# A change to a kernel

A Trainium2 kernel in raw Bass. Each change is traced through the code before it is run; then its result is given, and at the end why.

## The inputs

From the reference program:

~~~python
D_MODEL = 1024
BATCH = 1
SEQ = 1024
DEPTH = 1
DEC_BATCH = 8
DEC_SEQ = 4
PAST_LEN = 2048
PAGE_SIZE = 128
ATT_HEADS = 8
ATT_HEAD_DIM = 64
KV_HEADS = 2
ATT_GROUP = ATT_HEADS // KV_HEADS
ATT_WIDTH = ATT_HEADS * ATT_HEAD_DIM
ROPE_THETA = 500000.0
ATT_ROPE_DIMS = ATT_HEAD_DIM // 4
IDX_HEADS = 8
IDX_DIM = 64
IDX_ROPE_DIMS = IDX_DIM // 4
TOPK_MAX = 256
Q_BLOCK = 128
RET_HEADS = 4
RET_HEAD_DIM = 128
RET_WIDTH = RET_HEADS * RET_HEAD_DIM
RET_ROPE_THETA = 10000.0
RET_CHUNK = 128
MIX_WIDTH = ATT_WIDTH + RET_WIDTH
PEER_HEADS = 8
PEER_NKEYS = 128
PEER_EXPERTS = PEER_NKEYS * PEER_NKEYS
PEER_KEY_DIM = 128
PEER_HALF = PEER_KEY_DIM // 2
PEER_TOPK = 16
PEER_BLOCK = 128
NORM_EPS = 1e-6
GN_EPS = 1e-6
IN_SPLITS = (ATT_WIDTH, KV_HEADS * ATT_HEAD_DIM, KV_HEADS * ATT_HEAD_DIM,
             IDX_HEADS * IDX_DIM, IDX_DIM, IDX_HEADS,
             RET_WIDTH, RET_WIDTH, RET_WIDTH, RET_WIDTH)
IN_WIDTH = sum(IN_SPLITS)
F32 = jnp.float32
def setup_inputs(seed: int = 0) -> dict:
    key = jax.random.key(seed)
    ks = jax.random.split(key, 20)
    n_pages = PAST_LEN // PAGE_SIZE
    n_used = DEC_BATCH * n_pages
    n_phys = n_used + (n_used + 3) // 4
    perm = jax.random.permutation(ks[0], n_phys)[:n_used]
    page_table = perm.reshape(DEC_BATCH, n_pages).astype(jnp.int32)
    nrm = jax.random.normal
    return {
        'x_prompt': nrm(ks[1], (BATCH, SEQ, D_MODEL), F32),
        'x_sample': nrm(ks[2], (DEC_BATCH, DEC_SEQ, D_MODEL), F32),
        'cache_k': nrm(ks[3], (DEPTH, n_phys, PAGE_SIZE, KV_HEADS, ATT_HEAD_DIM), F32),
        'cache_v': nrm(ks[4], (DEPTH, n_phys, PAGE_SIZE, KV_HEADS, ATT_HEAD_DIM), F32),
        'cache_idx_k': nrm(ks[5], (DEPTH, n_phys, PAGE_SIZE, IDX_DIM), F32),
        'state_ret': nrm(ks[6], (DEPTH, DEC_BATCH, RET_HEADS, RET_HEAD_DIM, RET_HEAD_DIM), F32),
        'page_table': page_table,
        'norm_attn_w': 1.0 + 0.02 * nrm(ks[7], (DEPTH, D_MODEL), F32),
        'w_in': nrm(ks[8], (DEPTH, D_MODEL, IN_WIDTH), F32) * D_MODEL ** -0.5,
        'ret_gn_w': 1.0 + 0.02 * nrm(ks[9], (DEPTH, RET_WIDTH), F32),
        'w_out': nrm(ks[10], (DEPTH, MIX_WIDTH, D_MODEL), F32) * MIX_WIDTH ** -0.5,
        'norm_ffn_w': 1.0 + 0.02 * nrm(ks[11], (DEPTH, D_MODEL), F32),
        'peer_w_q': nrm(ks[12], (DEPTH, D_MODEL, PEER_HEADS * PEER_KEY_DIM), F32) * D_MODEL ** -0.5,
        'peer_sub_keys_1': nrm(ks[13], (DEPTH, PEER_NKEYS, PEER_HALF), F32) * PEER_HALF ** -0.5,
        'peer_sub_keys_2': nrm(ks[14], (DEPTH, PEER_NKEYS, PEER_HALF), F32) * PEER_HALF ** -0.5,
        'peer_u': nrm(ks[15], (DEPTH, PEER_EXPERTS, D_MODEL), F32) * D_MODEL ** -0.5,
        'peer_v': nrm(ks[16], (DEPTH, PEER_EXPERTS, D_MODEL), F32) * PEER_HEADS ** -0.5,
        'final_norm_w': 1.0 + 0.02 * nrm(ks[17], (D_MODEL,), F32),
    }
def setup_inputs(seed=0):
    import zlib
    import numpy as np
    out = dict(_drawn_inputs(seed))
    spreads = {}
    factors = {'ret_gn_w': 8.938, 'final_norm_w': 23.421, 'norm_ffn_w': 10.518, 'cache_k': 2.831}
    for name, (base, spread) in spreads.items():
        noise = np.random.default_rng([zlib.crc32(name.encode()), seed]).standard_normal(out[name].shape)
        drawn = base * np.exp(spread * noise) if base else spread * noise
        out[name] = jnp.asarray(drawn.astype(out[name].dtype))
    for name, factor in factors.items():
        out[name] = (out[name] * factor).astype(out[name].dtype)
    return out
~~~

## The kernel

This version passes the check below. Parts that the changes do not touch are left out, as marked.

~~~python
from contextlib import ExitStack
import numpy as np
import concourse.bass as bass
from concourse import mybir
F32 = mybir.dt.float32
I32 = mybir.dt.int32
U32 = mybir.dt.uint32
ALU = mybir.AluOpType
ACT = mybir.ActivationFunctionType
AX = mybir.AxisListType
P = 128
D = 1024
KC = D // P
SEQ = 1024
NB, NT = 8, 4
NS = NB * NT
PAST = 2048
PAGE = 128
TILES = SEQ // P
# ... lines 20 to 24 left out
HCS = 5
HA, HD, KVH = 8, 64, 2
HI = 8
HR, RD = 4, 128
QA, KA, VA, QI, KI, WI, QR, KR, VR, GR = 0, 512, 640, 768, 1280, 1344, 1352, 1864, 2376, 2888
INW = 3400
# ... lines 31 to 33 left out
PH, PK, NKEY, EXPERTS = 8, 16, 128, 128 * 128
SLOTS = PH * PK
CAND = PK + (PK - 1) * PK // 2
RING = 8
PAIR = 2
# ... lines 39 to 44 left out
HALF = P // 2
SL = PAST + NS
LOGG = [float(np.log1p(-(2.0 ** (-5.0 - h)))) for h in range(HR)]
def constants():
# ... lines 49 to 88 left out
    same = (tok[:, None] // NT == tok[None, :] // NT) & (tok[None, :] <= tok[:, None])
# ... lines 90 to 93 left out
    rows = np.arange(P) % NS // NT
# ... lines 95 to 98 left out
def claims(what, t, part):
# ... lines 100 to 135 left out
        names += [("sKT", b, c)] * (c < 4) + [("slog", b, c - 1)] * (c > 0)
    elif what == "smask":
        names.append(("smask",) + part)
    elif what == "sprobs":
        names.append(("spT",) + part)
# ... lines 141 to 147 stand in the diff
        names += [("wffn", t, j) for j in range(2)]
    elif what == "frow":
        names += [("wfin", t, j) for j in range(2)]
    return names
def freed_later(name):
    kind = name[0]
    if kind == "decayed":
        return ("decayed" if name[1] < TILES else "sdecayed", name[1], 0)
    if kind == "state":
        return ("carried", name[1], 0)
    if kind == "logit":
        return ("soften", name[1], name[2])
    if kind == "sstate":
        return ("sstated", TILES, name[1])
    if kind == "wiT":
        return ("swiT", name[1], 0)
    if kind == "snsum":
        return ("splace", name[1], 0)
    if kind == "smask":
# ... lines 167 to 177 left out
    for what, t, part in schedule:
        if what in ("hold", "sret"):
# ... lines 180 to 194 left out
class Step:
    def __init__(self, what, t, part, on="", cost=0.0, after=0, lag=1.2):
        self.entry = (what, t, part)
        self.on, self.cost, self.after, self.lag = on, cost, after, lag
# ... lines 199 to 202 left out
        steps = [Step("load", t, 0, "", 0, 1, 8.0)]
# ... lines 204 to 224 left out
        steps = [Step("load", t, 0, "", 0, 1, 12.0), Step("sheads", t, 0, "P", 3.0, 1, 2.5), Step("spad", t, 0, "D", 4.0, 2, 0.3),
                 Step("sdecay", t, 0, "P", 1.2, 2), Step("sdecayed", t, 0, "D", 4.5, 1, 0.3), Step("sret", t, 0, "P", 10.0, 1, 0.5)]
# ... lines 227 to 255 left out
def back_steps(t):
    n = heads_of(t)
    steps = [Step("resid", t, 0, "", 0, 0, 4.0)]
    for j in range(CHUNKS):
        if j == CHUNKS - 1:
            steps.append(Step("wrow", t, 0, "P", 2.0))
# ... lines 262 to 268 stand in the diff
    steps += [Step("cand", t, 0, "D", 1.7 * n / PH, 0, 0.3)]
    steps += [Step("best", t, i, "D", 3.5, 0, 0.3) for i in range(n // 2)]
    steps += [Step("gexp", t, 0)]
    steps += [Step("pick", t, i, "D", (1.6, 2.3, 2.3, 2.3, 2.3, 2.3, 2.3, 1.6)[i] * n / PH, 0, 0.3) for i in range(8)]
    return steps
def project_steps():
    steps, late = [], None
    for n in range(PIECES):
        for t in range(FIRST, TILES + 1):
            steps.append(Step("piece", t, n, "P", 3.5 if n != 5 else 1.7, 0, 0.7))
            if late:
                steps.append(Step("rotate", late[0], late[1], "D", 2.2 if 6 <= late[1] < ROTATED else 1.4 if late[1] < 6 else 0.0, 2, 0.3))
                if late[1] in (2, 5):
                    steps.append(Step("keep", late[0], late[1], "P", 0.4, 1, 0.6))
            late = (t, n)
    return steps + [Step("rotate", late[0], late[1], "D", 0.0, 1, 5.0)]
def units(t):
    return (SLOTS if t < TILES else SLOTS * NS // P) // PAIR
# ... lines 287 to 290 left out
        self.steps, self.at, self.ends = steps, 0, [0.0]
# ... lines 292 to 306 left out
PERIOD, LEAD, LAST, ROW, LATENCY, NEAR = 400.0, 150.0, 1.3, 2.62, 3.4, 0.4
def make_schedule():
    s = [("rows", 0, 0), ("rows", 1, 0)]
    for n in range(PIECES):
        s.append(("piece", 0, n))
        if n - 1 in (2, 5):
            s.append(("keep", 1, n - 1))
        s.append(("piece", 1, n))
        s.append(("rotate", 1, n))
        if n in (2, 5):
            s.append(("keep", 0, n))
        if n + 2 <= TILES:
            s.append(("rows", n + 2, 0))
    claimed = [name for entry in s for name in claims(*entry)]
    listed = set(s)
    clock = {"P": 0.0, "D": 0.0}
    fronts = [Stream(front_steps(t), (t - 2) * PERIOD - LEAD, PERIOD if t < TILES else LAST * PERIOD) for t in range(TILES + 1)]
    backs = [Stream(back_steps(t), (t - 1) * PERIOD, 0.9 * PERIOD) for t in range(TILES + 1)]
    front = back = 0
    project, projected = Stream(project_steps(), 1e5, PERIOD), []
# ... lines 327 to 333 stand in the diff
        n0 = SLOTS * t + PAIR * k
        if any(n >= 0 and n not in summed for n in range(n0 - 4, n0 - 4 + PAIR)):
            return None
        free = max(chosen[t], projected[0]) + LATENCY
        for n in range(SLOTS * t + PAIR * k - RING, SLOTS * t + PAIR * (k + 1) - RING):
# ... lines 339 to 345 stand in the diff
        if back <= TILES:
            yield "back", backs[back]
        if not projected:
            yield "project", project
# ... lines 350 to 352 left out
    def candidates():
        for kind, stream in heads():
# ... lines 355 to 363 left out
            if what == "load" and t:
                if t > 1 and not projected:
                    continue
                ready = max(ready, mixed[t - 1], projected[0] if t > 1 else 0.0)
            if what == "resid":
                if t not in mixed or (t and t - 1 not in seeded) or (t >= 2 and t - 2 not in finished):
# ... lines 370 to 380 stand in the diff
        t, k = pair
        if t in chosen and t not in seeded:
            yield "P", kept.get(t - 1, 0.0), -1e9, "seed"
        if t in seeded and (t, k) in weighed:
            yield "P", weighed[t, k] + 1.0, t * PERIOD + PERIOD * k / units(0), "sums"
        t = len(finished)
        if t in kept and (t + 1 in seeded or t == TILES):
            if t in rowed:
                yield "D", rowed[t], -1e8, "finish"
            elif not blocked(("frow", t, 0)):
                yield "P", kept[t] - 2.0, -1e8, "frow"
    while len(finished) <= TILES:
        choice = list(candidates())
        free = [c for c in choice if not c[0]]
        if free:
            on, start, _, kind = free[0]
        else:
            first = {o: min([max(clock[o], c[1]) for c in choice if c[0] == o], default=1e18) for o in clock}
            on = min(clock, key=first.get)
            near = [c for c in choice if c[0] == on and max(clock[on], c[1]) <= first[on] + NEAR]
            _, start, _, kind = min(near, key=lambda c: c[2])
            start = max(clock[on], start)
        if kind in ("front", "back", "project"):
            stream = project if kind == "project" else fronts[front] if kind == "front" else backs[back]
# ... lines 405 to 407 left out
            listed.add(e.entry)
            claimed += claims(*e.entry)
            if on:
                clock[on] = start + e.cost
            end = start + e.cost + e.lag
            stream.advance(end)
            if what == "keys":
# ... lines 415 to 422 stand in the diff
                front += 1
# ... lines 424 to 433 stand in the diff
            claimed += claims("frow", t, 0)
            clock["P"] = start + 2.0
            rowed[t] = clock["P"] + 0.3
        elif kind == "unit":
            t, k = dot
            s.append(("unit", t, k))
            rows_at = arrival(t, k)
            clock["D"] = start + PAIR * 1.32
            weighed[t, k] = clock["D"] + 1.2
            dot = (t, k + 1) if k + 1 < units(t) else (t + 1, 0)
        elif kind == "seed":
            s.append(("seed", pair[0], 0))
            clock["P"] = seeded[pair[0]] = start + 1.8
        elif kind == "sums":
            t, k = pair
            s.append(("sums", t, k))
            clock["P"] = start + PAIR * (1.0 if t < TILES else 1.75)
            for n in range(SLOTS * t + PAIR * k, SLOTS * t + PAIR * (k + 1)):
# ... lines 452 to 463 left out
def build(nc, x_p, x_s, cache_k, cache_v, cache_ik, state_in, pages, w_in, w_out, w_q, sk, uv,
# ... lines 465 to 481 left out
    def rows(t):
        return P if t < TILES else NS
    def x_of(t):
        return x_p[t * P:(t + 1) * P, :] if t < TILES else x_s
    with ExitStack() as ctx:
        def sb(name, shape, dt=F32):
            return ctx.enter_context(nc.sbuf_tensor(name, shape, dt))
        def sem(name):
            return ctx.enter_context(nc.semaphore(name))
        h_dram = nc.dram_tensor("h_scratch", (SEQ + NS, INW), F32, kind="Internal").ap()
        a_dram = nc.dram_tensor("a_scratch", (NB * HA * NT, HD), F32, kind="Internal").ap()
        weights = sb("weights", [P, 128 * 256])
        main = sb("main", [P, 344])
        dec = sb("dec", [P, 1024])
        keysT = sb("keysT", [P, 256])
        state = sb("state", [P, HR, RD])
        kv = sb("kv", [P, 2048 + SL])
        Hb = sb("Hb", [P, INW])
# ... lines 500 to 507 stand in the diff
        rt = sb("rt", [P, 2, P])
        colw = sb("colw", [P, 28])
        tiny = sb("tiny", [P, 64])
        nmx = sb("nmx", [P, 8])
        rs = sb("rs", [P, 8])
        rx = sb("rx", [P, TILES + 1])
        tinya = sb("tinya", [P, 4])
        tinyb = sb("tinyb", [P, 4])
        hv = sb("hv", [P, 8])
        gl = sb("gl", [P, 8])
        coef = sb("coef", [P, 8])
        xa = [weights[:, 12288 + 1024 * i:12288 + 1024 * (i + 1)] for i in range(2)]
        wch = [weights[:, 16384 + 2048 * i:16384 + 2048 * (i + 1)] for i in range(3)]
        xT = [mid[:].rearrange("p a n -> p (a n)").rearrange("p (k n) -> p k n", k=KC)]
        xT += [weights[:, 21504 + 1024 * t:21504 + 1024 * (t + 1)].rearrange("p (k n) -> p k n", k=KC) for t in range(1, TILES)]
        xT.append(weights[:, 29696:29952].rearrange("p (k n) -> p k n", k=KC))
# ... lines 524 to 528 left out
        nT = weights[:, 11264:12288].rearrange("p (k n) -> p k n", k=KC)
# ... lines 530 to 540 left out
        ident = main[:, 0:128]
# ... lines 542 to 557 left out
        S = spare[:, 2048:2048 + SL]
# ... lines 559 to 580 left out
        free = [sem(f"free{i}") for i in range(6)]
# ... lines 582 to 585 left out
        def claim(name):
            b, u = where(name)
            if u:
                nc.tensor.wait_ge(free[b], u)
            return psum[b]
        def fill(ins, name):
            ins.then_inc(full[where(name)[0]], 1)
        def filled(eng, name):
            b, u = where(name)
            eng.wait_ge(full[b], u + 1)
            return psum[b]
        def release(ins, name):
            ins.then_inc(free[where(name)[0]], 1)
        def released(eng, name):
            b, u = where(name)
            eng.wait_ge(free[b], u + 1)
        copied = released
# ... lines 603 to 630 left out
        chosen = sem("chosen")
# ... lines 632 to 634 left out
        packed = sem("packed")
        seeded = sem("seeded")
        row_in = [sem(f"row_in{i}") for i in range(RING)]
        row_used = sem("row_used")
        hval_ready = sem("hval_ready")
# ... lines 640 to 668 left out
        def _(sp):
            def store(dst, src):
                sp.dma_start(dst, src).then_inc(stored, 16)
                NSTORE[0] += 1
            def load_x(t):
# ... lines 674 to 676 left out
                sp.dma_start(xa[t % 2][0:rows(t), :], x_of(t)).then_inc(x_in[t % 2], 16)
            def load_piece(j):
# ... lines 679 to 682 left out
                sp.dma_start(wch[j % 3][:, 0:KC * w], w_in[:, KC * c0:KC * (c0 + w)]).then_inc(wch_in[j % 3], 16)
            def piece_out(t, n):
# ... lines 685 to 687 left out
                src, done = hc[k % HCS], hc_out[k % HCS]
# ... lines 689 to 692 left out
                sp.dma_start(h_dram[t * P:t * P + R, c0:c0 + w], src[0:R, 0:w]).then_inc(done, 16)
                ko, vo, io = (k_p, v_p, ik_p) if t < TILES else (k_s, v_s, ik_s)
                o0 = t * P if t < TILES else 0
                if n == 2:
                    sp.dma_start(ko[o0:o0 + R, :], src[0:R, 0:128]).then_inc(done, 16)
                    sp.dma_start(vo[o0:o0 + R, :], src[0:R, 128:256]).then_inc(done, 16)
                elif n == 5:
                    sp.dma_start(io[o0:o0 + R, :], src[0:R, 0:64]).then_inc(done, 16)
# ... lines 701 to 711 left out
            for what, t, part in schedule:
# ... lines 713 to 716 left out
                elif what == "piece":
                    if t == 0:
# ... lines 719 to 724 left out
                        if part == PIECES - 1:
# ... lines 726 to 732 left out
                            for dst, c0, w in ((k_p, KA, 128), (v_p, VA, 128), (ik_p, KI, 64)):
                                sp.dma_start(dst[0:P, :], Hb[:, c0:c0 + w]).then_inc(first_out, 16)
# ... lines 735 to 739 left out
                elif what == "load":
                    if t:
# ... lines 742 to 751 left out
                        sp.dma_start(Hb[0:R, :], h_dram[t * P:t * P + R, :]).then_inc(h_in, 16)
# ... lines 753 to 768 left out
                elif what == "sout":
                    g = part
                    sp.wait_ge(so_ready, g + 1)
                    for bb in range(4):
                        for c in range(KVH):
                            r0 = ((4 * g + bb) * HA + 4 * c) * NT
                            p0 = 32 * bb + 16 * c
                            sp.dma_start(a_dram[r0:r0 + 16, :], so[p0:p0 + 16, g, c * HD:(c + 1) * HD]).then_inc(so_out, 16)
# ... lines 777 to 779 left out
                    for b in range(NB):
                        dst = Hb[4 * b:4 * b + 4, 0:512].rearrange("p (g c d) -> p g c d", c=KVH, d=HD)
                        for c in range(KVH):
                            src = a_dram[b * 32 + 16 * c:b * 32 + 16 * (c + 1), :].rearrange("(g t) d -> t g d", t=NT)
                            sp.dma_start(dst[:, :, c, :], src).then_inc(att_in, 16)
                elif what == "resid":
                    if t:
                        sp.wait_ge(seeded, t)
                    sp.dma_start(h1[0:R, :], x_of(t)).then_inc(residual_in, 16)
# ... lines 789 to 795 left out
                        load_wout(i + 4)
                elif what == "pick" and part == 7 and t < TILES:
                    sp.wait_ge(chosen, t + 1)
                    load_wout(CHUNKS * (t + 1) + 2)
# ... lines 800 to 814 stand in the diff
            sp.wait_ge(y_out, 16 * (TILES + 1))
            sp.wait_ge(stored, 16 * NSTORE[0])
            sp.wait_ge(states_out, 16)
        @block.tensor
        def _(pe):
            def turn_rows(t, part):
                R = rows(t)
# ... lines 822 to 824 left out
                for g in range(2):
                    b = claim(("xT", t, g))
                    for k in range(4):
                        c = (4 * g + k) * P
                        mm = nc.tensor.transpose(b[:, k * R:(k + 1) * R], xa[t % 2][0:R, c:c + P], ident[0:R, 0:R])
                    fill(mm, ("xT", t, g))
            def piece(t, n):
                R = rows(t)
                j = n if t < FIRST else PIECES + n
                w = COLS[n][1]
                copied(pe, ("xT", t, 1))
                pe.wait_ge(wch_in[j % 3], 16 * (j // 3 + 1))
                b = claim(("proj", t, n))
                for k in range(KC):
                    mm = nc.tensor.matmul(b[0:R, 0:w], xT[t][:, k, 0:R], wch[j % 3][:, k * w:(k + 1) * w],
                                          start=(k == 0), stop=(k == KC - 1))
                fill(mm, ("proj", t, n))
            def keep_keys(t, n):
# ... lines 843 to 849 stand in the diff
                b = claim(("keysT", t, n))
                fill(nc.tensor.transpose(b[:, 0:R], src, ident[0:R, 0:R]), ("keysT", t, n))
            def turn(t, part):
                pe.wait_ge(h_in, 16 * (t + 1))
                name = TURNED[part]
                c0 = (QI, QA, QR, KR)[part]
                b = claim((name, t))
                for g in range(4):
                    mm = nc.tensor.transpose(b[:, g * P:(g + 1) * P], Hb[:, c0 + g * P:c0 + (g + 1) * P], ident)
                fill(mm, (name, t))
            def decay(t, part):
                copied(pe, ("qrT", t))
                copied(pe, ("krT", t))
                b = claim(("decayed", t))
                for h in range(HR):
                    mm = nc.tensor.matmul(b[:, h * P:(h + 1) * P], krT[:, h, :], qrT[:, h, :], start=True, stop=True)
                fill(mm, ("decayed", t))
# ... lines 867 to 939 left out
            def out(t, j):
# ... lines 941 to 946 left out
                for k in (k2, k2 + 1):
                    mm = nc.tensor.matmul(b[0:R, :], mixT[:, k, 0:R], wout_sb[i % 4][:, 512 * (k - k2):512 * (k - k2 + 1)],
                                          start=(k == 0), stop=(k == KC - 1))
                if j % 4 == 3:
                    fill(mm, ("out", t, n))
                else:
                    mm.then_inc(out_used, 1)
            def weight_rows(t, what, c0):
                for j in range(2):
                    b = claim((what, t, j))
                    for k in range(4):
                        col = colw[:, c0 + 4 * j + k:c0 + 4 * j + k + 1]
                        mm = nc.tensor.matmul(b[:, k * P:(k + 1) * P], col.broadcast_to((P, P)), ident, start=True, stop=True)
                    fill(mm, (what, t, j))
            def ffn_row(t, part):
                weight_rows(t, "wffn", 12)
            def final_row(t, part):
                weight_rows(t, "wfin", 20)
# ... lines 965 to 980 stand in the diff
                for h in (2 * i, 2 * i + 1):
                    for k in range(KC):
                        mm = nc.tensor.matmul(b[:, (h % 4) * R:(h % 4 + 1) * R], wq_sb[:, k, h * P:(h + 1) * P], nT[:, k, 0:R],
                                              start=(k == 0), stop=(k == KC - 1))
                if i % 2:
                    fill(mm, ("peerq", t, g))
            def match_keys(t, n):
                R = rows(t)
                copied(pe, ("peerq", t, 1))
                b = claim(("keys", t, n))
# ... lines 991 to 1011 left out
            def sums(t, k):
                W = HALF if t < TILES else NS
                n0 = SLOTS * t + PAIR * k
                pe.wait_ge(diag_ready, n0 + PAIR)
# ... lines 1016 to 1177 left out
        def _(dve):
# ... lines 1179 to 1210 left out
            def rotate(h, c0, n, hd, half, cos, sin, R):
# ... lines 1212 to 1221 left out
                return V.tensor_tensor(x2, x2, s1, ALU.add)
            def turn_piece(h, c, t, n):
                R, r = rows(t), rot[t]
# ... lines 1225 to 1227 left out
                    ins = rotate(h, c, KVH, HD, 8, r[:, 0:8], r[:, 8:16], R)
                    if t < TILES:
                        link(ins)
                        ins = V.tensor_copy(vall[:, t, :], h[:, c + 128:c + 256])
                    return ins
# ... lines 1233 to 1239 stand in the diff
                if t:
                    return
                if n == 0:
                    dve.wait_ge(rot_in, 32)
                if n < ROTATED:
                    copied(dve, ("proj", 0, n))
                    ins = turn_piece(Hb, COLS[n][0], 0, n)
# ... lines 1247 to 1251 left out
                elif n == PIECES - 1:
                    copied(dve, ("proj", 0, n))
                    V.memset(tiny[0:1, 39:40], 0.0).then_inc(h_in, 16)
# ... lines 1255 to 1295 left out
            def carried(t, part):
                b = filled(dve, ("state", t))
                for h in range(HR):
                    ins = V.scalar_tensor_tensor(state[:, h, :], state[:, h, :], float(np.exp(LOGG[h] * P)),
# ... lines 1300 to 1304 left out
                V.memset(tiny[0:1, 37:38], 0.0).then_inc(state_ready, 1)
            def scored(t, part):
# ... lines 1307 to 1314 left out
                else:
                    V.scalar_tensor_tensor(d, mid[:, m % 2, 0:w], wi, d, ALU.mult, ALU.add).then_inc(relu_used, 1)
# ... lines 1317 to 1335 left out
            def soften(t, h):
# ... lines 1337 to 1347 left out
                if nch == 2:
                    V.tensor_scalar(nmx[:, h:h + 1], tiny[:, 48:49], tiny[:, 49:50], -HD ** -0.5, ALU.max, ALU.mult).then_inc(logits_ready, 1)
                else:
                    V.tensor_scalar(nmx[:, h:h + 1], tiny[:, 48:49], -HD ** -0.5, None, ALU.mult).then_inc(logits_ready, 1)
                dve.wait_ge(logits_ready, 8 * t + h + 1)
            def mixed(t, part):
                dve.wait_ge(probs_ready, 8 * (t + 1))
                link(V.reciprocal(tiny[:, 50:58], rs[:, 0:8]))
                o = filled(dve, ("att", t))
                dst = Hb[:, 0:512].rearrange("p (h d) -> p h d", h=HA)
                release(V.tensor_tensor(dst, o[:, :].rearrange("p (h d) -> p h d", h=HA),
                                        tiny[:, 50:58, None].broadcast_to((P, HA, HD)), ALU.mult), ("att", t))
                released(dve, ("att", t))
                V.memset(tiny[0:1, 36:37], 0.0).then_inc(mix_ready, 1)
            def add(t, n):
                R = rows(t)
                dve.wait_ge(residual_in, 16 * (t + 1))
                b = filled(dve, ("out", t, n))
                release(V.tensor_tensor(h1[0:R, 512 * n:512 * (n + 1)], b[0:R, :], h1[0:R, 512 * n:512 * (n + 1)], ALU.add), ("out", t, n))
                released(dve, ("out", t, n))
            def norm(t, part):
# ... lines 1369 to 1380 stand in the diff
                for step in range(5):
                    for k, (vals, idxs, a) in enumerate(groups):
                        if step:
                            dve.wait_ge(dve_chain, last[k])
                        half = slice(0, 8) if step < 3 else slice(8, 16)
# ... lines 1386 to 1395 left out
            def top(t, i):
                copied(dve, ("keys", t, i // 2 if t < TILES else 0))
# ... lines 1398 to 1413 left out
            def pick_experts(t, i):
# ... lines 1415 to 1424 left out
                elif i < 7:
# ... lines 1426 to 1433 left out
                    else:
                        link(V.tensor_reduce(pick[:, a, 0:n], eq, AX.X, ALU.add))
                else:
                    g = gate[:, t % 2, 0:nh]
                    link(V.scalar_tensor_tensor(abf[:, 0, 0:n], pick[:, 0, 0:n], float(NKEY), pick[:, 1, 0:n], ALU.mult, ALU.add))
                    link(V.tensor_copy(eid[:, t % 2, 0:n], abf[:, 0, 0:n]))
                    dve.wait_ge(gate_exp, t + 1)
                    total = tiny[:, 50:50 + nh]
                    link(V.tensor_reduce(total, g, AX.X, ALU.add))
                    link(V.reciprocal(total, total))
                    V.tensor_tensor(g, g, total[:, :, None].broadcast_to((P, nh, PK)), ALU.mult).then_inc(chosen, 1)
# ... lines 1445 to 1456 stand in the diff
                dve.wait_ge(y_kept, t + 1)
                link(inverse_rms(tiny[0:R, 3:4], ykeep, R))
                for j in range(2):
                    b = filled(dve, ("wfin", t, j))
                    c = slice(512 * j, 512 * (j + 1))
                    release(V.scalar_tensor_tensor(ykeep[0:R, c], ykeep[0:R, c], tiny[0:R, 3:4], b[0:R, :], ALU.mult, ALU.mult), ("wfin", t, j))
            def spad(t, part):
# ... lines 1464 to 1466 left out
                q = Hb[0:NS, 0:512].rearrange("p (h d) -> p h d", h=HA)
# ... lines 1468 to 1470 left out
                link(V.tensor_scalar(ptf[:], ptf[:], 8.0, main[:, 276:277], ALU.mult, ALU.add))
                V.tensor_copy(gi[:], ptf[:]).then_inc(gi_ready, 1)
            def sdecayed(t, part):
                copied(dve, ("qrT", t))
# ... lines 1475 to 1484 left out
            def skd(t, k):
                if k >= 2:
                    filled(dve, ("sstate", k - 2))
                V.tensor_scalar(mid[0:NS, k % 2, :], Hb[0:NS, KR:KR + 512], s32[:, 132 + k:133 + k], None, ALU.mult).then_inc(kdm_ready, 1)
            def sstated(t, k):
                b = filled(dve, ("sstate", k))
                for h in range(HR):
                    ins = V.scalar_tensor_tensor(states[:, k, h, :], states[:, k, h, :], float(np.exp(LOGG[h] * NT)),
# ... lines 1493 to 1497 left out
                V.memset(tiny[0:1, 36:37], 0.0).then_inc(states_new, 1)
            def sstored(t, part):
                V.memset(tiny[0:1, 38:39], 0.0).then_inc(kd_ready, 1)
# ... lines 1501 to 1535 left out
            def sexp(t, g):
                released(dve, ("smask", g, 4))
                link(V.tensor_reduce(tiny[:, 48:49], tiny[:, 40:45], AX.X, ALU.max))
                V.tensor_scalar(nmx[:, g:g + 1], tiny[:, 48:49], -HD ** -0.5, None, ALU.mult).then_inc(smax_ready, 1)
            def sout(t, g):
# ... lines 1541 to 1545 left out
                V.memset(tiny[0:1, 36:37], 0.0).then_inc(so_ready, 1)
                if g == 1:
                    V.memset(tiny[0:1, 38:39], 0.0).then_inc(mix_ready, 1)
# ... lines 1549 to 1557 left out
        def _(act):
            A = nc.scalar
            def turned_rows(t, part):
                R = rows(t)
                if t == 0:
                    act.wait_ge(consts_in, 32)
                    A.activation(tinya[0:1, 0:4], main[0:1, 0:4], ACT.Copy).then_inc(act_chain, 1)
# ... lines 1565 to 1586 left out
            def keep_keys(t, n):
# ... lines 1588 to 1595 left out
                A.activation(tinya[0:1, 0:1], tinya[0:1, 1:2], ACT.Copy).then_inc(keys_kept, 1)
            def turn(t, part):
# ... lines 1598 to 1601 left out
                if part < 2:
                    dst = (qiT, qaT)[part]
                    src = b[:, :].rearrange("p (g n) -> p g n", g=4)
# ... lines 1605 to 1609 left out
            def silu(t, part):
# ... lines 1611 to 1618 left out
                A.activation(Hb[0:R, KR:KR + 512], Hb[0:R, GR:GR + 512], ACT.Silu).then_inc(silu_ready, 1)
# ... lines 1620 to 1627 left out
            def attend(t, step):
                nch = (t + 4) // 4
                if 2 <= step < HA + 2:
                    g = step - 2
                    for c in range(nch):
# ... lines 1633 to 1637 left out
                        release(A.activation(mid[:, m % 2, 0:n * P], b[:, 0:n * P], ACT.Copy), ("pT", t, g, c))
            def soften(t, h):
# ... lines 1640 to 1642 left out
                A.activation(s_h, s_h, ACT.Exp, bias=nmx[:, h:h + 1], scale=HD ** -0.5, accum_out=rs[:, h:h + 1]).then_inc(probs_ready, 1)
            def keep(t, name, dst, g):
                R = rows(t)
                b = filled(act, (name, t, g))
                src = b[:, 0:4 * R].rearrange("p (k n) -> p k n", k=4)
                release(A.activation(dst[:, 4 * g:4 * g + 4, 0:R], src, ACT.Copy), (name, t, g))
            def turn_mix(t, part):
                R = rows(t)
                keep(t, "mixT", mixT, 0)
                b = filled(act, ("mixT", t, 1))
                for k in range(4):
                    ins = A.activation(mixT[:, 4 + k, 0:R], b[:, k * R:(k + 1) * R], ACT.Copy, scale=colw[:, 8 + k:9 + k])
                release(ins, ("mixT", t, 1))
# ... lines 1656 to 1663 stand in the diff
            def match_keys(t, n):
                if t:
                    act.wait_ge(chosen, t)
                b = filled(act, ("keys", t, n))
                release(A.activation(keys_sb[:, 512 * n:512 * (n + 1)], b[:, :], ACT.Copy), ("keys", t, n))
            def gate_exps(t, part):
                act.wait_ge(gate_shifted, t + 1)
                g = gate[:, t % 2, 0:heads_of(t)]
                A.activation(g, g, ACT.Exp).then_inc(gate_exp, 1)
            def unit(t, k):
                select = halves if t < TILES else fold
                W = HALF if t < TILES else NS
                gates = gate[:, t % 2].rearrange("p h k -> p (h k)")
                n0 = SLOTS * t + PAIR * k
                c = n0 % RING
                act.wait_ge(hval_ready, n0 // PAIR + 1)
                A.activation(gl[:, c:c + PAIR], hv[:, c:c + PAIR], ACT.Gelu).then_inc(gelu_ready, 1)
                act.wait_ge(gelu_ready, n0 // PAIR + 1)
# ... lines 1682 to 1685 left out
                act.wait_ge(coef_ready, n0 // PAIR + 1)
                for n in range(n0, n0 + PAIR):
                    if n >= 4:
                        act.wait_ge(row_used, n - 3)
                    A.activation(diag[:, n % 4, 0:W], select[:, 0:W], ACT.Copy, scale=coef[:, n % RING:n % RING + 1]).then_inc(diag_ready, 1)
            def ycopy(t, part):
                R = rows(t)
                act.wait_ge(row_used, SLOTS * t + PAIR * units(t))
# ... lines 1694 to 1696 left out
                A.activation(ykeep[0:R, 512:1024], yacc[0:R, 512:1024], ACT.Copy).then_inc(y_kept, 1)
            def sheads(t, part):
                b = filled(act, ("qiT", t))
                for a, first, pair in ((0, 0, 0), (0, 1, 5), (1, 1, 0), (1, 0, 4)):
                    src = b[:, NS * pair:NS * (pair + 4)].rearrange("p (h b t) -> p h b t", h=4, b=NB)
# ... lines 1702 to 1734 left out
            def sexp(t, g):
                act.wait_ge(smax_ready, g + 1)
                A.activation(S[:, 0:SL], S[:, 0:SL], ACT.Exp, bias=nmx[:, g:g + 1], scale=HD ** -0.5, accum_out=rs[:, g:g + 1]).then_inc(sexp_ready, 1)
# ... lines 1738 to 1754 left out
        def _(pool):
# ... lines 1756 to 1760 left out
            def unit(t, k):
                if k == 0:
# ... lines 1763 to 1768 left out
                    pool.wait_ge(chosen, t + 1)
                for s in range(PAIR * k, PAIR * k + PAIR):
                    n = SLOTS * t + s
                    if n >= RING:
                        pool.wait_ge(row_used, n - RING + 1)
# ... lines 1774 to 1830 left out
def kernel(x_prompt, x_sample, cache_k, cache_v, cache_idx_k, state_ret, page_table,
# ... lines 1832 to 1845 left out
    arrays = {
# ... lines 1847 to 1851 left out
        "w_in": _np.concatenate([a(w_in)[0][:, order_in][:, c:c + w].reshape(KC, P, w).transpose(1, 0, 2).reshape(P, KC * w)
                                 for c, w in COLS], axis=1), "w_out": a(w_out)[0][order_out].reshape(4, 2, P, 2, 512).transpose(3, 0, 2, 1, 4).reshape(CHUNKS, P, D), "w_q": a(peer_w_q)[0], "sk": sk,
        "uv": _np.concatenate([a(peer_u)[0], a(peer_v)[0]], axis=1),
        "cols": _np.concatenate([a(norm_attn_w).reshape(8, P).T, a(ret_gn_w).reshape(4, P).T,
# ... lines 1856 to 1862 stand in the diff
        feed[f"in_{name}"] = v
        args.append(nc.dram_tensor(f"in_{name}", v.shape, _mybir.dt.from_np(v.dtype), kind="ExternalInput").ap())
    for name, shape in _OUTS:
        args.append(nc.dram_tensor(f"out_{name}", shape, F32, kind="ExternalOutput").ap())
# ... lines 1867 to 1874 left out
~~~

## The check

Each version is built for the chip and then run in the instruction-level simulator with its race detector on. The run must end, and the outputs must be finite and agree with the reference within bounds. A version can fail by a data race, a semaphore race, a deadlock, NaN or inf, wrong values, a read of memory that it has not written, or a refusal by the build. The simulator fills memory that was never written with NaN and refuses most reads of bytes that still belong to an earlier tile.

## Change 1, to the kernel above

~~~diff
--- before.py
+++ after.py
@@ -141,7 +141,7 @@
     elif what == "mixT":
         names += [("mixT", t, g) for g in range(2)]
     elif what == "nT":
-        names += [("nT", t, g) for g in range(2)]
+        names += [("nT", t, h) for h in range(2 if t < TILES else 1)]
     elif what == "keys":
         names.append(("keys", t, part))
     elif what == "wrow":
@@ -262,7 +262,7 @@
         steps.append(Step("out", t, j, "P", 1.8, 1 if j in (0, 4) else 0, 0.4))
         if j % 4 == 3:
             steps.append(Step("add", t, j // 4, "D", 0.8, 1, 4.0 if j == 3 else 0.3))
-    steps += [Step("norm", t, 0, "D", 5.5, 0, 0.3), Step("nT", t, 0, "P", 2.6, 1, 1.8)]
+    steps += [Step("norm", t, 0, "D", 7.0, 0, 0.3), Step("pack", t, 0, "", 0, 1, 0.0), Step("nT", t, 0, "P", 3.0, 1, 1.8)]
     steps += [Step("peerq", t, i, "P", 3.8, 1 if i == 0 else 0) for i in range(4)]
     steps += [Step("keys", t, i, "P", 1.0, 1 if i == 0 else 0) for i in range(4 if t < TILES else 1)]
     steps += [Step("top", t, i, "D", 3.4, 1 if i == 0 else 0, 0.3) for i in range(n)]
@@ -327,7 +327,7 @@
     project.due = [1e5 if e.on == "P" else -1e6 for e in project.steps]
     rows_at = 0.0
     chosen, keyed, mixed, seeded, finished, kept = {}, {}, {}, {}, {}, {}
-    normed, packed, rowed = {}, {}, {}
+    rowed = {}
     weighed, summed = {}, {}
     dot, pair = (0, 0), (0, 0)
     def arrival(t, k):
@@ -339,7 +339,7 @@
             if n >= 0 and n not in summed:
                 return None
             free = max(free, summed.get(n, 0.0) + LATENCY)
-        return max(free, rows_at, packed[t] - PAIR * ROW) + PAIR * ROW
+        return max(free, rows_at) + PAIR * ROW
     def heads():
         if front <= TILES:
             yield "front", fronts[front]
@@ -370,11 +370,8 @@
                     continue
                 ready = max(ready, mixed[t], seeded.get(t - 1, 0.0))
             yield e.on, ready, stream.due[stream.at], kind
-        t = len(packed)
-        if t in normed and dot == (t, 0):
-            yield "", 0.0, 0.0, "pack"
         t, k = dot
-        if t in chosen and t in packed and projected:
+        if t in chosen and projected:
             at = arrival(t, k)
             if at is not None:
                 yield "D", at, t * PERIOD + PERIOD * k / units(0), "unit"
@@ -415,8 +412,6 @@
                 keyed[t] = end
             if what == "mixT":
                 mixed[t] = end
-            if what == "norm":
-                normed[t] = end
             if stream.head() is None and kind == "project":
                 projected.append(end)
             elif stream.head() is None and kind == "front":
@@ -424,10 +419,6 @@
             elif stream.head() is None:
                 chosen[t] = end
                 back += 1
-        elif kind == "pack":
-            t = len(packed)
-            s.append(("pack", t, 0))
-            packed[t] = max(normed[t], clock["D"]) + 4.5
         elif kind == "frow":
             t = len(rowed)
             s.append(("frow", t, 0))
@@ -500,8 +491,7 @@
         spare = sb("spare", [P, 2048 + SL])
         mid = sb("mid", [P, 2, 512])
         h1 = sb("h1", [P, D])
-        xn = sb("xn", [P, D])
-        xp = sb("xp", [P, 2, D])
+        xp = sb("xp", [P, 2, 2, D])
         eid = sb("eid", [P, 2, SLOTS], I32)
         gate = sb("gate", [P, 2, PH, PK])
         diag = sb("diag", [P, 4, HALF])
@@ -800,15 +790,13 @@
                     load_wout(CHUNKS * (t + 1) + 3)
                 elif what == "pack":
                     copied(sp, ("wffn", t, 1))
-                    if t:
-                        sp.wait_ge(hval_ready, SLOTS * t // PAIR)
                     if t < TILES:
                         for g in range(2):
-                            for q in range(2):
-                                sp.dma_start(xp[HALF * q:HALF * (q + 1), g, :], xn[HALF * g:HALF * (g + 1), :]).then_inc(packed, 16)
+                            here, there = slice(HALF * g, HALF * (g + 1)), slice(HALF * (1 - g), HALF * (2 - g))
+                            sp.dma_start(xp[there, t % 2, g, :], xp[here, t % 2, g, :]).then_inc(packed, 16)
                     else:
-                        for q in range(P // NS):
-                            sp.dma_start(xp[NS * q:NS * (q + 1), 0, :], xn[0:NS, :]).then_inc(packed, 16)
+                        for q in range(1, P // NS):
+                            sp.dma_start(xp[NS * q:NS * (q + 1), t % 2, 0, :], xp[0:NS, t % 2, 0, :]).then_inc(packed, 16)
                 elif what == "finish":
                     copied(sp, ("wfin", t, 1))
                     sp.dma_start(y_p[t * P:t * P + R, :] if t < TILES else y_s, ykeep[0:R, :]).then_inc(y_out, 16)
@@ -843,7 +831,7 @@
                 R = rows(t)
                 if t == 0:
                     pe.wait_ge(first_rotated, 1 if n == 2 else 2)
-                    src = Hb[:, KA:KA + 128] if n == 2 else xn[:, 0:128]
+                    src = Hb[:, KA:KA + 128] if n == 2 else xp[:, 1, 1, 0:128]
                 else:
                     pe.wait_ge(rotated, turned_at[(t, n)] + 1)
                     src = hc[piece_no[(t, n)] % HCS][0:R, 0:128] if n == 2 else hc[piece_no[(t, n)] % HCS][0:R, 128:256]
@@ -965,16 +953,17 @@
             def turn_norm(t, part):
                 R = rows(t)
                 copied(pe, ("wffn", t, 1))
-                for g in range(2):
-                    b = claim(("nT", t, g))
-                    for k in range(4):
-                        c = (4 * g + k) * P
-                        mm = nc.tensor.transpose(b[:, k * R:(k + 1) * R], xn[0:R, c:c + P], ident[0:R, 0:R])
-                    fill(mm, ("nT", t, g))
+                n = min(R, HALF)
+                for h in range(R // n):
+                    b = claim(("nT", t, h))
+                    p = slice(n * h, n * (h + 1))
+                    for k in range(KC):
+                        mm = nc.tensor.transpose(b[:, k * n:(k + 1) * n], xp[p, t % 2, h, k * P:(k + 1) * P], ident[p, p])
+                    fill(mm, ("nT", t, h))
             def peer_queries(t, i):
                 R = rows(t)
                 g = i // 2
-                copied(pe, ("nT", t, 1))
+                copied(pe, ("nT", t, 1 if t < TILES else 0))
                 if t == 0 and i == 0:
                     pe.wait_ge(weights_in, 16)
                 b = claim(("peerq", t, g)) if i % 2 == 0 else bank(("peerq", t, g))
@@ -1233,7 +1222,7 @@
                 if n == 5:
                     link(rotate(h, c, 1, HD, 8, r[:, 0:8], r[:, 8:16], R))
                     link(V.tensor_scalar(h[0:R, c + HD:c + HD + HI], h[0:R, c + HD:c + HD + HI], HI ** -0.5 * HD ** -0.5, None, ALU.mult))
-                    twice = xn[0:R, 0:128] if t == 0 else h[0:R, 128:256]
+                    twice = xp[:, 1, 1, 0:128] if t == 0 else h[0:R, 128:256]
                     return V.tensor_copy(twice.rearrange("p (a d) -> p a d", a=2), h[0:R, None, c:c + HD].broadcast_to((R, 2, HD)))
                 return rotate(h, c, 2, RD, 64, r[:, 16:80], r[:, 80:144], R)
             def first_piece(t, n):
@@ -1369,12 +1358,13 @@
                 R = rows(t)
                 inverse_rms(tiny[0:R, 2:3], h1, R).then_inc(h1_ready, 1)
                 dve.wait_ge(h1_ready, t + 1)
-                if t:
-                    dve.wait_ge(packed, 64 * t)
                 for j in range(2):
                     b = filled(dve, ("wffn", t, j))
                     c = slice(512 * j, 512 * (j + 1))
-                    release(V.scalar_tensor_tensor(xn[0:R, c], h1[0:R, c], tiny[0:R, 2:3], b[0:R, :], ALU.mult, ALU.mult), ("wffn", t, j))
+                    for g in range(2 if t < TILES else 1):
+                        p = slice(HALF * g, HALF * (g + 1)) if t < TILES else slice(0, NS)
+                        ins = V.scalar_tensor_tensor(xp[p, t % 2, g, c], h1[p, c], tiny[p, 2:3], b[p, :], ALU.mult, ALU.mult)
+                    release(ins, ("wffn", t, j))
                 released(dve, ("wffn", t, 1))
             def top16(groups):
                 last = [0] * len(groups)
@@ -1445,12 +1435,12 @@
                     dve.wait_ge(chosen, t + 1)
             def unit(t, k):
                 if k == 0:
-                    dve.wait_ge(packed, 64 * (t + 1))
+                    dve.wait_ge(packed, 32 * (t + 1) if t < TILES else 32 * t + 16 * (P // NS - 1))
                 for s in range(PAIR * k, PAIR * k + PAIR):
                     n = SLOTS * t + s
                     dve.wait_ge(row_in[n % RING], 16 * (n // RING + 1))
                     u = ring[:, n % RING, 0:D]
-                    ins = V.tensor_tensor_reduce(u, u, xp[:, s % 2 if t < TILES else 0, :], 1.0, 0.0, ALU.mult, ALU.add, hv[:, n % RING:n % RING + 1])
+                    ins = V.tensor_tensor_reduce(u, u, xp[:, t % 2, s % 2 if t < TILES else 0, :], 1.0, 0.0, ALU.mult, ALU.add, hv[:, n % RING:n % RING + 1])
                 ins.then_inc(hval_ready, 1)
             def finish(t, part):
                 R = rows(t)
@@ -1656,8 +1646,11 @@
             def turn_norm(t, part):
                 if t >= 2:
                     act.wait_ge(y_out, 16 * (t - 1))
-                keep(t, "nT", nT, 0)
-                keep(t, "nT", nT, 1)
+                n = min(rows(t), HALF)
+                for h in range(rows(t) // n):
+                    b = filled(act, ("nT", t, h))
+                    src = b[:, 0:KC * n].rearrange("p (k n) -> p k n", k=KC)
+                    release(A.activation(nT[:, :, n * h:n * (h + 1)], src, ACT.Copy), ("nT", t, h))
             def peer_queries(t, i):
                 if i % 2:
                     keep(t, "peerq", mixT, i // 2)
@@ -1856,7 +1849,7 @@
                                   a(norm_ffn_w).reshape(8, P).T, a(final_norm_w).reshape(8, P).T], axis=1),
         "c_rope": rope, "c_main": main, "c_dec": dec, "c_s32": s32, "c_s128": s128, "c_fold": fold,
     }
-    nc = _bacc.Bacc("TRN2", target_bir_lowering=False, num_devices=1)
+    nc = _bacc.Bacc("TRN2", target_bir_lowering=False, num_devices=1, dynamic_dma_scratch_size=4096)
     feed, args = {}, []
     for name in _NAMES:
         v = _np.ascontiguousarray(arrays[name])
~~~

### Trace

1. Hunks in order.
- `claims`: "nT" gives two names for t<8 and one for t=8.
- `back_steps`: "pack" becomes a step after "norm"; costs change.
- `make_schedule`: the dicts `normed` and `packed`, the pack candidate gated by `dot == (t, 0)`, and the `packed` terms for units all go.
- Buffers: `xn` [128,1024] goes; `xp` becomes [128,2,2,1024].
- SP pack: the `hval_ready` wait goes; 2 DMAs instead of 4 (3 for t=8), inside `xp`.
- PE: `keep_keys` source, `turn_norm` by half tiles, and the `nT` wait index.
- DVE: `twice`, `norm` (loses `packed` wait), `unit` (new counts and slot).
- ACT: `turn_norm` copies by half.
- Build: `dynamic_dma_scratch_size=4096`.

2. Layout. For t<8, `norm` writes `xp[p, t % 2, g, c]` with p = 0:64 for g=0 and 64:128 for g=1. Pack g=0 copies 0:64 to 64:128 in slot 0; g=1 copies 64:128 to 0:64 in slot 1. Each slot then holds its 64 tokens in both halves, as the four old DMAs gave. For t=8, rows 0:32 of `xp[.,0,0]` are written and q=1,2,3 fill 32:128. Every byte that `unit` reads has a writer.

3. Operand legality in `norm`. Out, `h1[p,c]`, `tiny[p,2:3]` and `b[p,:]` all start at partition 0 or 64, so the quadrants match, and only `b` is in PSUM. The last write carries `release`; the Trainium skill's VectorE queue is strict FIFO, so the g=0 write precedes it.

4. Transposes. h=1 takes `xp[64:128, ...]` with `ident[64:128, 64:128]`, a 64x64 identity on the same partitions. Output columns are 8*64=512 fp32, 2 KiB, exactly one bank. h=0 and h=1 use different row tiles; could they share a bank? Each has its own `claim(("nT", t, h))`, and a reused bank waits for `free`, so they do not meet. For t=8, n=32, one pass, 256 columns. ACT copies `b[:, 0:KC * n]` viewed as (8, n) into `nT[:, :, n*h:n*(h+1)]`, which matches. `copied(pe, ("nT", t, 1 if t < TILES else 0))` names the last claim.

5. PE reads the written half while pack writes the other half of that slot: disjoint partitions. Scratch `xp[:, 1, 1, 0:128]` is written at first piece 5 and read by `keep_keys(0, 5)`. Its overwriters are `norm(1)` and, behind it, pack(1), which come after tile 1's adds have waited on later PE matmuls. That read is closed.

6. Reuse of a slot: `norm(2)` and pack(2) overwrite slot 0 that units of tile 0 read. `resid` for t=2 requires tile 0 in `finished` and waits `seeded` 2, and that seed follows all tile 0's sums on PE; those waited `diag_ready`, which follows `hval_ready`. Pack(2) further waits `copied(sp, ("wffn", t, 1))`, released by DVE after those reads. Closed for data.

7. Space. `xn` 4 KiB + `xp` 8 KiB becomes 16 KiB, a growth of 4 KiB per partition. The DMA scratch argument appears to be reduced, against the skill's 16 KiB carveout. The full total cannot be formed, and whether 4096 bytes suffices for the row gathers is in left-out lines.

8. Counts of `packed`. Tile t<8 adds 32; tile 8 adds 48. `unit(t, 0)` waits 32*(t+1), and 256+48=304 at the end. Totals agree. The question is whether pack(t+1) can increment before the wait for tile t is passed. Removed guards: SP's `hval_ready, SLOTS * t // PAIR`, the schedule's `dot == (t, 0)`, and DVE's `packed, 64 * t` in `norm`.

9. Middle tiles, t=3 to 4. `resid` of 4 needs tile 2 finished and tile 3 seeded, so chosen. By then `unit(3,0)` has its rows and a due time of 3*400, while the last add and the norm of tile 4 come after about 14 us of out matmuls. `unit(3,0)` is expected first on DVE, and pack(4) waits for `norm(4)` behind it. Ordered.

10. First tiles, t=0 to 1. A unit needs `t in chosen and projected`. `resid` of 1 needs only `mixed[1]` and tile 0 seeded; the `finished` test starts at t>=2. Front 1 is exempt from projection (`if t > 1 and not projected`). The seed of 0 needs only `chosen[0]`. So back 1 may run before projection ends.

11. Does it? `COLS` is left out, but `wch` slots of 2048 = 8*256 columns and the rotate widths suggest 14 pieces. Projection then takes 7*(13*3.5+1.7) = about 330 us of P, at due 1e5, behind everything else. Back 0 needs about 27+2+14+17+7 = 67 us of DVE after its outs; front 1 runs beside it. `norm(1)` would be listed well before `projected`, so before `unit(0, 0)`. Front costs are partly unseen.

12. Consequence. DVE order is `norm(0)` ... `norm(1)` ... `unit(0,0)`. SP issues pack(0)'s two DMAs, then, after wffn(1,1) is released, pack(1)'s two. SP never waits on `packed`, and neither does `norm(1)` now. If nothing else proves pack(0) landed, all four can be in flight when DVE waits `packed >= 32`. The skill warns that two DMAs sharing one semaphore let a later one's increments fill an earlier one's count, and that queue order is not completion order. In that case increments of pack(1) could help meet the wait with slot g=1 not yet filled.

13. Does another line order pack(0) before pack(1)? Pack(1) waits only `wffn`, which descends from `norm(1)`, `resid`, `seeded` and `chosen`. The peer queries read `nT`, taken from the directly written halves, so nothing in back 0 consumes the copies. No printed line closes it with a wait on `packed`. In time pack(0) should land long before, so values would be right; the order merely seems unproved.

14. Weighing. Layout, transposes, banks and slot reuse hold. The fault is the shared `packed` count between tiles 0 and 1, dependent on the schedule estimate of step 11. It would be reported as a semaphore race ahead of any data symptom. The forecast is a semaphore race, with doubt about unseen schedule gates and about whether the detector counts this.

Verdict before the run: it fails with a semaphore race (chance of passing: 39 in 100).

### Result

The version passed the check. It also gave the right result on a Trainium2 chip.

## Why change 1 passed

A near version failed with a data race:

~~~text
PsumBankConflict: PSUM bank conflict (core 0): PE WRITE(bank2) and the earlier PE WRITE(bank2) both use PSUM bank 2, partitions 0-31, and nothing orders them: the earlier instruction is PE instruction #654 and engine PE is only synchronized with PE instructions through #640. PSUM collision: two Tensor Engine matmuls from different row tiles (stationary operands at SBUF partitions 0 and 64, tiling mode 64x128) write the same PSUM bank quadrant (partitions 0-127 and 0-127) without ordering. The PE array runs different row tiles of one tiling mode concurrently; on trn2 this is NRT error 1004 (PSUM_COLLISION) at 4 or more fp32 columns per matmul and silently wrong sums at 1-2 columns.
[cut]
~~~

From that version to this one:

~~~diff
--- before.py
+++ after.py
@@ -142,5 +142,5 @@
         names += [("mixT", t, g) for g in range(2)]
     elif what == "nT":
-        names += [("nT", t, g) for g in range(2)]
+        names += [("nT", t, h) for h in range(2 if t < TILES else 1)]
     elif what == "keys":
         names.append(("keys", t, part))
@@ -954,17 +954,15 @@
                 R = rows(t)
                 copied(pe, ("wffn", t, 1))
-                for g in range(2):
-                    b = claim(("nT", t, g))
-                    for k in range(4):
-                        c = (4 * g + k) * P
-                        for h in range(2 if t < TILES else 1):
-                            r0, n = (HALF * h, HALF) if t < TILES else (0, NS)
-                            mm = nc.tensor.transpose(b[:, k * R + r0:k * R + r0 + n], xp[r0:r0 + n, t % 2, h, c:c + P],
-                                                     ident[r0:r0 + n, r0:r0 + n])
-                    fill(mm, ("nT", t, g))
+                n = min(R, HALF)
+                for h in range(R // n):
+                    b = claim(("nT", t, h))
+                    p = slice(n * h, n * (h + 1))
+                    for k in range(KC):
+                        mm = nc.tensor.transpose(b[:, k * n:(k + 1) * n], xp[p, t % 2, h, k * P:(k + 1) * P], ident[p, p])
+                    fill(mm, ("nT", t, h))
             def peer_queries(t, i):
                 R = rows(t)
                 g = i // 2
-                copied(pe, ("nT", t, 1))
+                copied(pe, ("nT", t, 1 if t < TILES else 0))
                 if t == 0 and i == 0:
                     pe.wait_ge(weights_in, 16)
@@ -1649,6 +1647,9 @@
                 if t >= 2:
                     act.wait_ge(y_out, 16 * (t - 1))
-                keep(t, "nT", nT, 0)
-                keep(t, "nT", nT, 1)
+                n = min(rows(t), HALF)
+                for h in range(rows(t) // n):
+                    b = filled(act, ("nT", t, h))
+                    src = b[:, 0:KC * n].rearrange("p (k n) -> p k n", k=KC)
+                    release(A.activation(nT[:, :, n * h:n * (h + 1)], src, ACT.Copy), ("nT", t, h))
             def peer_queries(t, i):
                 if i % 2:
~~~

The riskiest place is the two half-tile transposes in `turn_norm`. For t<8 their operands start at SBUF partitions 0 and 64, so they are different row tiles, while every output covers PSUM partitions 0-127. The PSUM skill page gives the deciding rule, and the message agrees: different row tiles of one tiling mode may not write one bank quadrant without ordering.

The near version claimed one bank per `g` and, for each `k`, issued both `h` transposes into it at `k * R + r0`, with no wait between them. The message names two PE writes in bank 2, the earlier of them PE #654, with stationary partitions 0 and 64; that these are the `nT` transposes follows from the diff, which changes no other PE write, and from the pass.

This version calls `b = claim(("nT", t, h))` once per half. All eight transposes of a half share a row tile and fill 8*64 = 512 fp32 columns, exactly one bank. `where` is not printed, but both cases close. Two different banks cannot collide, and a reused bank waits at `nc.tensor.wait_ge(free[b], u)` for its previous user's release, which ACT attaches after `filled`.

ACT's `nT[:, :, n * h:n * (h + 1)]` matches the new column order. Tile 8 has one name in `claims` and one half, so PE waits on index 0. The kernel before the change transposed whole rows from `xn[0:R, ...]`, one row tile.

The trace in hindsight. Step 4 closed the real risk correctly. The forecast failed on steps 13 and 14: step 13 passed over DVE's `residual_in` wait in `add`, ahead of `norm(1)`, for a load that SP issues after pack(0). Step 11 put projection "at due 1e5, behind everything else". The printed chooser compares due only within `near`, the candidates starting within `NEAR` of the earliest. A projection piece therefore takes P whenever nothing else can start that soon. Projection fills gaps, and the claim that `norm(1)` is listed "well before `projected`" was not established. If `unit(0, 0)` comes first on DVE, its `packed` wait precedes the wffn(1,1) release that pack(1) needs. Step 12 stated this unproved order as fact, and step 14 made it the verdict.

The pass does not show which order was built. With both packs in flight, the shared count would be the hazard the DMA skill page describes; nothing here shows that they are.

Step 3 rested on strict FIFO. The VectorE page's held rule supports it too: the g=1 write starts in another quadrant than the g=0 write, so by that model it starts after the earlier one has finished.

To carry over. When a transpose is split by source partition into row tiles of one tiling mode, give each row tile its own claimed PSUM bank, or a wait or an explicit drain before the bank is reused, even if the output columns are disjoint. Before calling a shared DMA semaphore racy, establish from the issue order and the waits that both DMAs can be in flight at the wait.
